# Transformer trunk block: convolution and attention branches, cross attention, gated MLP

A Trainium2 kernel in Tile, and a series of changes to it. Each change is traced through the code, then its result is given.

The kernel runs one block on 512 tokens of width 1024: a normalised input feeds long-convolution, short-convolution and neighbourhood-attention branches, whose gated sum passes an output product, cross attention to 256 memory rows and a gated MLP. Most matrix products stay close to fp32 accuracy by splitting each operand into high and low parts, and `mm3` issues three matmuls per pair into PSUM. PSUM has eight banks in two tags of four, `mm` for products and `aux` for scores, transposes and column norms. SBUF pools open and close on a left and a right stack, and a tile takes its slot at its first write. Dependencies between tiles and the release of slots order the engines; no semaphore is written by hand.

## The inputs

The reference program's inputs, by name, type and shape:

~~~text
x: float32 [1, 512, 1024]
mem: float32 [1, 256, 1024]
norm_gains: float32 [1, 6, 1024]
mem_norm: float32 [1, 1024]
w_in: float32 [1, 1024, 7680]
gate_bias: float32 [1, 3, 1024]
hy_short_w: float32 [1, 3, 1536]
hy_w1: float32 [1, 33, 64]
hy_b1: float32 [1, 64]
hy_w2: float32 [1, 64, 64]
hy_b2: float32 [1, 64]
hy_w3: float32 [1, 64, 2048]
hy_freq: float32 [1, 2, 64]
hy_bias: float32 [1, 2, 512]
na_rpb: float32 [1, 8, 15, 31]
sc_conv_w: float32 [1, 3, 512]
w_branch: float32 [1, 3, 512, 1024]
w_out: float32 [1, 1024, 1024]
xa_wq: float32 [1, 1024, 1024]
xa_wkv: float32 [1, 1024, 2048]
xa_wo: float32 [1, 1024, 1024]
ffn_up: float32 [1, 1024, 5632]
ffn_conv: float32 [1, 3, 5632]
ffn_down: float32 [1, 2816, 1024]
~~~

## The kernel

This version passes the check below. Parts that the changes do not touch are left out, as marked.

~~~python
from contextlib import ExitStack
import concourse.bass as bass
from concourse import mybir
F32 = mybir.dt.float32
F32R = mybir.dt.float32r
ACT = mybir.ActivationFunctionType
ALU = mybir.AluOpType
AX = mybir.AxisListType
PSUM = bass.MemoryType.PSUM
P = 128
L = 512
D = 1024
M = 256
KD = D // P
CH = 512
FF = 2816
KF = FF // P
EPS = 1e-6
PI = 3.1415925
G0, G2, G4, GM = 0, 8, 16, 24
GB = 32
HYW = GB + 24
SCW = HYW + 36
FFW = SCW + 12
NCOL = FFW + 132
def f(ap):
    return ap.bitcast(F32)
def rev(ap):
    pat = [list(q) for q in ap.ap]
    step, n = pat[-1]
    pat[-1] = [-step, n]
    return bass.AP(ap.tensor, ap.offset + (n - 1) * step, pat)
def shaped(ap, offset, *dims):
    return bass.AP(ap.tensor, ap.offset + offset, [list(ap.ap[0])] + [list(q) for q in dims])
class Trunk:
    def __init__(self, ctx, tc, d, dump=None):
        self.ctx, self.tc, self.nc, self.d = ctx, tc, tc.nc, d
        self.dump = dump or (lambda *a: None)
        self.blocks, self.share = 0, 0
        self.base = ctx.enter_context(tc.tile_pool(name="base", bufs=1))
        self.dram = ctx.enter_context(tc.tile_pool(name="scratch", bufs=1, space=bass.MemoryType.DRAM))
        self.psum = ctx.enter_context(tc.tile_pool(name="psum", bufs=1, space=PSUM))
    def pool(self, name, **kw):
        return self.tc.tile_pool(name=name, bufs=1, reuse_waits="tile", **kw)
    def mm_bank(self):
        return self.psum.tile([P, 512], F32, tag="mm", bufs=4, name="mm")
    def aux_bank(self):
        return self.psum.tile([P, 512], F32, tag="aux", bufs=4, name="aux")
    def tmp(self, tag, shape=(P, 512), bufs=2, dtype=F32):
        return self.base.tile(list(shape), dtype, tag=tag, bufs=bufs, name=tag)
    def high(self, out, in_, scale=1.0):
        self.nc.scalar.activation(out=out, in_=in_, func=ACT.Copy, bias=0.0, scale=scale)
    def low(self, out, in_, high, eng=None):
        (eng or self.nc.vector).tensor_tensor(out=out, in0=in_, in1=f(high), op=ALU.subtract)
    def split(self, out_h, out_l, in_):
        self.high(out_h, in_)
        self.low(out_l, in_, out_h)
    def mm3(self, out, a, b, first, last):
        (ah, al), (bh, bl) = a, b
        mm = self.nc.tensor.matmul
        mm(out, ah, bh, start=first, stop=False)
        mm(out, ah, bl, start=False, stop=False)
        mm(out, al, bh, start=False, stop=last)
    def block(self, src):
        b = self.base
        raw = b.tile([P, 1024], F32, tag="wr", bufs=3, name="wr")
        self.nc.sync.dma_start(out=raw[:], in_=src)
        h = b.tile([P, 1024], F32R, tag="wh", bufs=4, name="wh")
        lo = b.tile([P, 1024], F32R, tag="wl", bufs=4, name="wl")
        self.high(h[:], raw[:])
        self.low(lo[:], raw[:], h[:], self.nc.gpsimd if self.turn() else None)
        return h, lo
    def turn(self):
        self.blocks += 1
        return self.share and self.blocks % self.share == 0
    def colvec(self, c):
        return self.cols[:, c : c + 1]
    def constants(self):
        nc, b, d = self.nc, self.base, self.d
        self.cols = b.tile([P, NCOL], F32, name="cols")
        nc.sync.dma_start(out=self.cols[:], in_=d["cols"])
        self.ident = b.tile([P, P], F32, name="ident")
        nc.sync.dma_start(out=self.ident[:], in_=d["ident"])
        self.ones = b.tile([P, P], F32, name="ones")
        nc.vector.memset(self.ones[:], 1.0)
        self.half = b.tile([P, 4], F32, name="half")
        nc.vector.memset(self.half[:], -0.5)
        self.eps = b.tile([P, 1], F32, name="eps")
        nc.vector.memset(self.eps[:], EPS)
    def rstd(self, ssq, n, eng=None):
        nc = self.nc
        r = self.tmp("rstd", (P, 4), bufs=4)
        (eng or nc.gpsimd).tensor_scalar(out=r[:, :n], in0=ssq, scalar1=1.0 / D, scalar2=EPS, op0=ALU.mult, op1=ALU.add)
        q = self.tmp("rstq", (P, 4), bufs=4)
        nc.gpsimd.tensor_tensor(out=q[:, :n], in0=r[:, :n], in1=self.half[:, :n], op=ALU.pow)
        return q
    def norm_columns(self, pool, src, n, gcol, name, keep):
        nc = self.nc
        nt = n // P
        raws, tot = [], None
        for k in range(KD):
            raw = pool.tile([P, n], F32, tag="nc_raw", bufs=KD, name="nc_raw")
            nc.sync.dma_start(out=raw[:], in_=src[:, k, :])
            sq = pool.tile([P, n], F32, tag="nc_sq", bufs=4, name="nc_sq")
            nc.scalar.activation(out=sq[:], in_=raw[:], func=ACT.Square)
            raws.append(raw)
            if k:
                nc.vector.tensor_tensor(out=sq[:], in0=sq[:], in1=tot[:], op=ALU.add)
            tot = sq
        ps = self.aux_bank()
        for j in range(nt):
            nc.tensor.matmul(ps[:, j : j + 1], tot[:, j * P : (j + 1) * P], self.ones[:, 0:1], start=j == 0, stop=j == nt - 1)
        r = self.rstd(ps[:, :nt], nt, nc.vector)
        bc = self.aux_bank()
        dg = pool.tile([P, nt, P], F32, name="diag")
        nc.vector.tensor_tensor(out=dg[:], in0=shaped(self.ident[:], 0, [0, nt], [1, P]), in1=shaped(r[:], 0, [1, nt], [0, P]),
                                op=ALU.mult)
        nc.tensor.matmul(bc[:, :n], self.ones[:], dg[:].rearrange("p a b -> p (a b)"), start=True, stop=True)
        hs, ls = [], []
        for k in range(KD):
            t = pool.tile([P, n], F32, tag="nc_sq", bufs=4, name="nc_t")
            nc.vector.scalar_tensor_tensor(
                out=t[:], in0=raws[k][:], scalar=self.colvec(gcol + k), in1=bc[:, :n], op0=ALU.mult, op1=ALU.mult
            )
            h = keep.tile([P, n], F32R, tag=name + "h", bufs=KD, name=name + "h")
            lo = keep.tile([P, n], F32R, tag=name + "l", bufs=KD, name=name + "l")
            self.split(h[:], lo[:], t[:])
            hs.append(h)
            ls.append(lo)
        return hs, ls
    def project(self, src, x, n=L):
        h, lo = self.block(src)
        ps = self.mm_bank()
        for k in range(KD):
            c = slice(k * P, (k + 1) * P)
            self.mm3(ps[:, :n], (h[:, c], lo[:, c]), (x[0][k][:], x[1][k][:]), k == 0, k == KD - 1)
        return ps
    def conv3(self, out, ps, col):
        nc = self.nc
        w0, w1, w2 = col
        nc.scalar.activation(out=out, in_=ps, func=ACT.Copy, bias=0.0, scale=self.colvec(w1))
        nc.vector.scalar_tensor_tensor(
            out=out[:, 1:L], in0=ps[:, 0 : L - 1], scalar=self.colvec(w0), in1=out[:, 1:L], op0=ALU.mult, op1=ALU.add
        )
        nc.vector.scalar_tensor_tensor(
            out=out[:, 0 : L - 1], in0=ps[:, 1:L], scalar=self.colvec(w2), in1=out[:, 0 : L - 1], op0=ALU.mult, op1=ALU.add
        )
    def sine(self, pool, ps, rows, bcol, fcol, name):
        nc, v = self.nc, self.nc.vector
        a, t, n = (pool.tile([rows, L], F32, tag="sin" + s, bufs=1, name=name) for s in "atn")
# ... lines 151 to 161 left out
    def filter_net(self, pool, keep):
        nc, d = self.nc, self.d
        sm = pool.tile([P, 4], F32, name="hysmall")
        nc.sync.dma_start(out=sm[:], in_=d["hy_small"])
        self.small = sm
        z = pool.tile([33, L], F32, name="z")
        nc.sync.dma_start(out=z[:], in_=d["z"])
        w1 = pool.tile([33, 64], F32, name="w1")
        nc.sync.dma_start(out=w1[:], in_=d["hy_w1"])
        w2 = pool.tile([64, P], F32, name="w2")
# ... lines 172 to 178 left out
        hs = keep.tile([P, L], F32R, name="h2s")
# ... lines 180 to 182 left out
    def filters(self, pool, hs):
        nc, d = self.nc, self.d
        mats = {}
        for n in ("cos", "sin"):
            raw = pool.tile([P, 1024], F32, tag="fraw", bufs=1, name="fraw")
            nc.sync.dma_start(out=raw[:], in_=d["hy_" + n])
            h, lo = (pool.tile([P, 4, 256], F32R, name=n + s) for s in "hl")
            self.split(h[:], lo[:], raw[:].rearrange("p (a b) -> p a b", a=4))
            mats[n] = (h, lo)
        self.kd = self.dram.tile([2, 4, P, 2, 2, 256], F32, name="kd")
        for o in range(2):
            raw = pool.tile([P, 1024], F32, tag="fraw", bufs=1, name="fraw")
            nc.sync.dma_start(out=raw[:], in_=d["hy_w3"][o])
            bias = pool.tile([1, CH], F32, tag="od", bufs=2, name="hybias")
            nc.sync.dma_start(out=bias[:], in_=d["hy_bias"][:, o, :])
            w3a = pool.tile([P, 1024], F32R, name="w3a")
            w3b = pool.tile([P, 1024], F32R, name="w3b")
# ... lines 200 to 204 left out
            for t in range(4):
                dec = pool.tile([P, CH], F32, tag="dec", bufs=2, name="dec")
                nc.sync.dma_start(out=dec[:], in_=d["decay"][:, t, :])
                part = []
                for way in range(2):
# ... lines 210 to 214 left out
                    e = pool.tile([P, CH], F32, tag="hfb%d" % way, bufs=2, name="hfb")
# ... lines 216 to 219 left out
                for n, op in (("a", ALU.add), ("b", ALU.subtract)):
                    s = pool.tile([P, CH], F32, tag="ab" + n, bufs=1, name="ab" + n)
# ... lines 222 to 224 left out
                    h = pool.tile([P, CH], F32R, tag="h" + n, bufs=4, name="h" + n)
                    lo = pool.tile([P, CH], F32R, tag="l" + n, bufs=4, name="l" + n)
                    self.split(h[:], lo[:], s[:])
                    ab[n, t] = (h[:], lo[:])
            for ft in range(2):
                kt = [pool.tile([P, 2, 2, 256], F32, tag="kt", bufs=2, name="kt") for _ in range(2)]
                for ri, (n, m) in enumerate((("a", "cos"), ("b", "sin"))):
# ... lines 232 to 239 left out
                    od = pool.tile([P, CH], F32, tag="od", bufs=2, name="od")
# ... lines 241 to 252 left out
    def hyena_consts(self, pool):
        nc, d = self.nc, self.d
        self.phi = {}
        for n in ("fp", "fm", "ip", "im"):
            raw = self.base.tile([P, 1024], F32, tag="wr", bufs=3, name="wr")
            nc.sync.dma_start(out=raw[:], in_=d["hy_" + n])
            h, lo = (pool.tile([P, 1024], F32R, name=n + s) for s in "hl")
            self.split(h[:], lo[:], raw[:])
            self.phi[n] = (h, lo)
    def hyena_project(self, pool, c, x):
        got = []
        for part in range(3):
            for i in range(2):
                blk = part * 4 + 2 * c + i
                ps = self.project(self.d["w_in"][blk], x)
                t = pool.tile([P, L], F32, tag="vx%d" % part, bufs=4, name="vx%d" % part)
                self.conv3(t[:], ps[:], [HYW + tap * 12 + blk for tap in range(3)])
                got.append(t)
        return got[0:2], got[2:4], got[4:6]
    def long_conv(self, pool, c, o, v, gate):
        nc = self.nc
        sh = pool.tile([P, 4, 256], F32R, tag="sh", bufs=1, name="sh")
        sl = pool.tile([P, 4, 256], F32R, tag="sl", bufs=1, name="sl")
        for i in range(2):
            s = pool.tile([P, 2, 256], F32, tag="sfold", bufs=2, name="sfold")
# ... lines 278 to 287 left out
        for ft in range(4):
            k = pool.tile([P, 2, 256], F32, tag="kst", bufs=5, name="kst")
# ... lines 290 to 301 left out
            a, b = (pool.tile([P, 2, 256], F32, tag="cm" + s, bufs=2, name="cm" + s) for s in "ab")
            nc.vector.tensor_tensor(out=a[:], in0=pm3, in1=k[:], op=ALU.mult)
            nc.vector.tensor_tensor(out=b[:], in0=pm3, in1=shaped(k[:], 256, [-256, 2], [1, 256]), op=ALU.mult)
            y = pool.tile([P, 2, 256], F32, tag="cy", bufs=2, name="cy")
            nc.gpsimd.tensor_tensor(out=y[:, 0, :], in0=a[:, 0, :], in1=a[:, 1, :], op=ALU.subtract)
            nc.vector.tensor_tensor(out=y[:, 1, :], in0=b[:, 0, :], in1=b[:, 1, :], op=ALU.add)
            h = pool.tile([P, 2, 256], F32R, tag="yh", bufs=4, name="yh")
            lo = pool.tile([P, 2, 256], F32R, tag="yl", bufs=4, name="yl")
# ... lines 310 to 312 left out
        for i in range(2):
# ... lines 314 to 323 left out
            ws = pool.tile([P, 256], F32, tag="ws", bufs=2, name="ws")
            self.high(ws[:], uw[:, 256:512])
            y = pool.tile([P, 512], F32, tag="yc", bufs=2, name="yc")
# ... lines 327 to 329 left out
    def short_conv(self, pool, x):
        nc = self.nc
        out = []
        for i in range(4):
            pc = self.project(self.d["w_in"][28 + i], x)
            cg = pool.tile([P, L], F32, tag="scc", bufs=1, name="scc")
            self.high(cg[:], pc[:])
            px = self.project(self.d["w_in"][32 + i], x)
            cx = pool.tile([P, L], F32, tag="scx", bufs=1, name="scx")
            nc.vector.tensor_tensor(out=cx[:], in0=px[:], in1=cg[:], op=ALU.mult)
            t = pool.tile([P, L], F32, tag="sct", bufs=1, name="sct")
            self.conv3(t[:], cx[:], [SCW + tap * 4 + i for tap in range(3)])
            pb = self.project(self.d["w_in"][24 + i], x)
            y = pool.tile([P, L], F32, tag="yc", bufs=4, name="yc")
# ... lines 344 to 346 left out
    BASES = (0, 8, 24, 32)
    def values(self, pool, x):
# ... lines 349 to 358 left out
        vd = self.dram.tile([8, 64, CH], F32, name="vd")
        for j in range(4):
            t = pool.tile([P, CH], F32, tag="npt", bufs=2, name="vraw")
# ... lines 362 to 364 left out
        for b in range(4):
            for j in range(2):
                t = pool.tile([P, CH], F32, tag="v", bufs=8, name="v")
# ... lines 368 to 370 left out
    def natten(self, pool, yp, x):
        nc, d = self.nc, self.d
        mask = pool.tile([P, 3, 32], F32, name="mask")
# ... lines 374 to 376 left out
        for hp in range(4):
            pq = self.project(d["w_in"][12 + hp], x)
            qs = []
            for e in range(2):
                own, oth = slice(64 * e, 64 * e + 64), slice(64 - 64 * e, 128 - 64 * e)
                qa = pool.tile([P, L], F32R, tag="qa", bufs=4, name="qa")
# ... lines 383 to 389 left out
            for e in range(2):
                own, oth = slice(64 * e, 64 * e + 64), slice(64 - 64 * e, 128 - 64 * e)
                ka = pool.tile([P, L], F32R, tag="ka", bufs=4, name="ka")
                kb = pool.tile([P, L], F32R, tag="kb", bufs=4, name="kb")
# ... lines 394 to 401 left out
            for e in range(2):
                h = 2 * hp + e
                g = pool.tile([P, 8, 48], F32, tag="rpb", bufs=2, name="rpb")
# ... lines 405 to 407 left out
                for i, x0 in enumerate((16, 8, 0)):
                    t = pool.tile([P, 8, 32], F32, tag="gm%d" % i, bufs=2, name="gm")
# ... lines 410 to 413 left out
                for bp in range(2):
# ... lines 415 to 421 left out
                    s = pool.tile([P, 2, 256], F32, tag="nas", bufs=2, name="nas")
                    for i in range(2):
                        b = 2 * bp + i
                        nc.vector.scalar_tensor_tensor(
                            out=s[:, i, :].rearrange("p (r c) -> p r c", r=8),
                            in0=ps[:, i * 256 : (i + 1) * 256].rearrange("p (r c) -> p r c", r=8),
                            scalar=0.125, in1=gm[(0, 1, 1, 2)[b]][:], op0=ALU.mult, op1=ALU.add,
                        )
                    self.softmax(pool, s, s, 1.0)
# ... lines 431 to 433 left out
                    pt = pool.tile([P, 512], F32, tag="npt", bufs=2, name="npt")
                    (self.high if bp else nc.vector.tensor_copy)(pt[:], tr[:])
                    for i in range(2):
                        b = 2 * bp + i
                        for j in range(2):
                            nc.tensor.matmul(
                                po[64 * e : 64 * e + 64, b * P : (b + 1) * P], v[b, j][:, h * 64 : (h + 1) * 64],
                                pt[:, (2 * i + j) * P : (2 * i + j + 1) * P],
                                start=b == 0 and j == 0, stop=b == 3 and j == 1,
                            )
            hi, lo = (yp.tile([P, L], F32R, tag="yb" + q, bufs=4, name="yb" + q) for q in "hl")
            src = shaped(po[:], 7 * 16 + 15, [128, 4], [-16, 8], [-1, 16])
            nat = [[16, 4], [64, 8], [1, 16]]
            self.high(shaped(hi[:], 0, *nat), src)
            self.low(shaped(lo[:], 0, *nat), src, shaped(hi[:], 0, *nat))
            out.append((hi[:], lo[:]))
        return out
    def softmax(self, pool, out, s, scale):
        nc = self.nc
        nm, sm, rs = (self.tmp("smx" + q, (P, 2), bufs=4) for q in "msr")
        nc.vector.tensor_reduce(out=nm[:], in_=s[:], axis=AX.X, op=ALU.max, negate=True)
        if scale != 1.0:
            nc.vector.tensor_scalar(out=nm[:], in0=nm[:], scalar1=scale, scalar2=None, op0=ALU.mult)
        for i in range(2):
            nc.scalar.activation(out=out[:, i, :], in_=s[:, i, :], func=ACT.Exp, bias=nm[:, i : i + 1], scale=scale,
                                 accum_out=sm[:, i : i + 1])
        nc.vector.reciprocal(out=rs[:], in_=sm[:])
        for i in range(2):
            nc.vector.tensor_scalar(out=out[:, i, :], in0=out[:, i, :], scalar1=rs[:, i : i + 1], scalar2=1.0,
                                    op0=ALU.mult, op1=ALU.mult)
    def split_tiles(self, pool, name, ys):
        out = []
        for y in ys:
            h, lo = (pool.tile([P, L], F32R, tag=name + q, bufs=4, name=name + q) for q in "hl")
            self.split(h[:], lo[:], y[:])
            out.append((h[:], lo[:]))
        return out
    def gate(self, pool, b, dt, x, tag, bufs):
        ps = self.project(self.d["w_in"][36 + 8 * b + dt], x)
        g = pool.tile([P, L], F32, tag=tag, bufs=bufs, name=tag)
        self.nc.scalar.activation(out=g[:], in_=ps[:], func=ACT.Sigmoid, bias=self.colvec(GB + 8 * b + dt), scale=1.0)
        return g
    def branch(self, w, i, y):
        ps = self.mm_bank()
        for k in range(4):
            c = slice(i * 512 + k * P, i * 512 + (k + 1) * P)
            self.mm3(ps[:], (w[0][:, c], w[1][:, c]), y[k], k == 0, k == 3)
        return ps
    def merge_first(self, pool, dp, x, ya, yc):
# ... lines 483 to 490 left out
        for i in range(2):
            ps = self.branch(w, i, yc)
            nc.vector.tensor_tensor(out=gc[i][:], in0=ps[:], in1=gc[i][:], op=ALU.mult)
            nc.gpsimd.tensor_tensor(out=gs[i][:], in0=gs[i][:], in1=gc[i][:], op=ALU.add)
        gb = [self.gate(pool, 1, 2 * dp + i, x, "gmid", 4) for i in range(2)]
        return gs, gb
    def merge_last(self, mp, dp, first, yb):
# ... lines 498 to 501 left out
        for i in range(2):
            ps = self.branch(w, i, yb)
            nc.vector.tensor_tensor(out=gb[i][:], in0=ps[:], in1=gb[i][:], op=ALU.mult)
            nc.vector.tensor_tensor(out=gs[i][:], in0=gs[i][:], in1=gb[i][:], op=ALU.add)
            h, lo = (mp.tile([P, L], F32R, tag="m" + q, bufs=KD, name="m" + q) for q in "hl")
            self.split(h[:], lo[:], gs[i][:])
            out.append((h, lo))
        return out
    def token_product(self, wres, src, lhs, gain, gain2, ht, between=None):
        w = {}
        late = None
        for kp in range(4):
            w[0, kp] = self.block(src[0, kp])
        for kp in range(4):
            raw = self.base.tile([P, 1024], F32, tag="wr", bufs=3, name="wr")
            self.nc.sync.dma_start(out=raw[:], in_=src[1, kp])
            h, lo = (wres.tile([P, 1024], F32R, tag="wres" + q, bufs=4, name="wres") for q in "hl")
            self.split(h[:], lo[:], raw[:])
            w[1, kp] = (h, lo)
        for j in range(4):
            js = slice(j * P, (j + 1) * P)
            banks = []
            for n in range(2):
                ps = self.mm_bank()
                for k in range(KD):
                    c = slice((k % 2) * 512, (k % 2 + 1) * 512)
                    self.mm3(ps[:], tuple(q[:, js] for q in lhs[k]), tuple(q[:, c] for q in w[n, k // 2]), k == 0, k == KD - 1)
                banks.append(ps)
            if j == 0 and between:
                between()
            if late is not None:
                self.turn_tile(j - 1, late, ht)
            self.post_norm(j, banks, gain)
            late = self.pre_norm(j, gain2)
        return lambda: self.turn_tile(3, late, ht)
    def gain(self, i):
        g = self.res.tile([P, D], F32, tag="gb", bufs=2, name="gb")
        self.nc.sync.dma_start(out=g[:], in_=self.d["gains"][i].partition_broadcast(P))
        return g
    def square_sum(self, acc, in_, junk):
        self.nc.scalar.activation(out=junk, in_=in_, func=ACT.Square, accum_out=acc)
    def rstd_sqrt(self, ssq, rest=None):
        nc, v = self.nc, self.nc.vector
        bias = self.eps[:, 0:1]
        if rest is not None:
            e = self.tmp("rste", (P, 1), bufs=4)
            v.tensor_scalar(out=e[:], in0=rest, scalar1=1.0 / D, scalar2=EPS, op0=ALU.mult, op1=ALU.add)
            bias = e[:]
        q = self.tmp("rstr", (P, 1), bufs=4)
        nc.scalar.activation(out=q[:], in_=ssq, func=ACT.Sqrt, bias=bias, scale=1.0 / D)
        m = self.tmp("rstm", (P, 1), bufs=4)
        v.tensor_scalar(out=m[:], in0=ssq, scalar1=1.0 / D, scalar2=bias, op0=ALU.mult, op1=ALU.add)
        r = self.tmp("rsto", (P, 1), bufs=4)
        v.reciprocal(out=r[:], in_=q[:])
        v.scalar_tensor_tensor(out=q[:], in0=r[:], scalar=r[:, 0:1], in1=m[:], op0=ALU.mult, op1=ALU.mult)
        v.tensor_scalar(out=q[:], in0=q[:], scalar1=-0.5, scalar2=1.5, op0=ALU.mult, op1=ALU.add)
        v.tensor_tensor(out=r[:], in0=r[:], in1=q[:], op=ALU.mult)
        return r
    def post_norm(self, j, banks, gain):
        nc = self.nc
        acc = self.tmp("ssqp", (P, 2), bufs=4)
        t = self.res.tile([P, D], F32, tag="nt", bufs=2, name="nt")
        for n in range(2):
            self.square_sum(acc[:, n : n + 1], banks[n][:], t[:, n * 512 : (n + 1) * 512])
        r = self.rstd_sqrt(acc[:, 1:2], acc[:, 0:1])
        for n in range(2):
            c = slice(n * 512, (n + 1) * 512)
            nc.vector.scalar_tensor_tensor(out=t[:, c], in0=banks[n][:], scalar=r[:, 0:1], in1=gain[:, c],
                                           op0=ALU.mult, op1=ALU.mult)
        nc.vector.tensor_tensor(out=self.xr[j][:], in0=self.xr[j][:], in1=t[:], op=ALU.add)
    def pre_norm(self, j, gain):
        x = self.xr[j]
        acc = self.tmp("ssqx", (P, 1), bufs=4)
        t = self.res.tile([P, D], F32, tag="nt", bufs=2, name="nt")
        self.square_sum(acc[:], x[:], t[:])
        r = self.rstd_sqrt(acc[:])
        self.nc.vector.scalar_tensor_tensor(out=t[:], in0=x[:], scalar=r[:, 0:1], in1=gain[:], op0=ALU.mult, op1=ALU.mult)
        return t
    def turn_tile(self, j, t, ht):
        js = slice((j % 2) * P, (j % 2 + 1) * P)
        h, lo = ht[j // 2]
        for q in range(2):
            tr = self.aux_bank()
            for k in range(4):
                c = q * 512 + k * P
                self.nc.tensor.transpose(tr[:, k * P : (k + 1) * P], t[:, c : c + P], self.ident[:])
            t3 = tr[:].rearrange("p (a b) -> p a b", a=4)
            self.split(h[:, 4 * q : 4 * q + 4, js], lo[:, 4 * q : 4 * q + 4, js], t3)
    def halves(self, pool, name):
        return [tuple(pool.tile([P, KD, 256], F32R, tag=name + q, bufs=2, name=name + q) for q in "hl") for i in range(2)]
    def project_half(self, ps, w, ht, i):
        for k in range(KD):
            c = slice(k * P, (k + 1) * P)
            self.mm3(ps[:, i * 256 : (i + 1) * 256], tuple(q[:, c] for q in w), tuple(q[:, k, :] for q in ht[i]),
                     i == 0 and k == 0, i == 1 and k == KD - 1)
    def keys(self, kv, mem, tiles):
        km = []
        for kt in tiles:
            ps = self.project(self.d["xa_wk"][kt], mem, M)
            h, lo = (kv.tile([P, M], F32R, tag="km" + q, bufs=KD, name="km") for q in "hl")
            self.split(h[:], lo[:], ps[:, :M])
            km.append((h[:], lo[:]))
        return km
    def memory_values(self, vm, mem, n):
        banks = [self.mm_bank() for _ in range(2)]
        for kp in range(4):
            h, lo = self.block(self.d["xa_wv"][n, kp])
            for kk in range(2):
                k = 2 * kp + kk
                c = slice(kk * 512, (kk + 1) * 512)
                for j in range(2):
                    js = slice(j * P, (j + 1) * P)
                    self.mm3(banks[j][:], (mem[0][k][:, js], mem[1][k][:, js]), (h[:, c], lo[:, c]), k == 0, k == KD - 1)
        c = slice(n * 512, (n + 1) * 512)
        for j in range(2):
            self.split(vm[j][0][:, c], vm[j][1][:, c], banks[j][:])
    def query(self, pool, ht, kt):
        w = self.block(self.d["xa_wq"][kt])
        ps = self.mm_bank()
        for i in range(2):
            self.project_half(ps, w, ht, i)
        h, lo = (pool.tile([P, L], F32R, tag="qo" + s, bufs=10, name="xq") for s in "hl")
        self.split(h[:], lo[:], ps[:])
        return h, lo
    def scores(self, pool, h, q, km):
        out = []
        for tp in range(2):
            ps = self.aux_bank()
            for i in range(2):
                js = slice((2 * tp + i) * P, (2 * tp + i + 1) * P)
                for kk in range(2):
                    kt = 2 * h + kk
                    self.mm3(ps[:, i * 256 : (i + 1) * 256], tuple(s[:, js] for s in q[kt]), km[kt],
                             i == 0 and kk == 0, i == 1 and kk == 1)
            s = pool.tile([P, 2, 256], F32, tag="xas", bufs=4, name="xas")
            self.softmax(pool, s, ps[:].rearrange("p (a b) -> p a b", a=2), 0.0625)
            out.append(s)
        return out
    def turn_scores(self, pool, ss):
        pt = []
        for j in range(2):
            tr = self.aux_bank()
            for i in range(4):
                self.nc.tensor.transpose(tr[:, i * P : (i + 1) * P], ss[i // 2][:, i % 2, j * P : (j + 1) * P], self.ident[:])
            hi, lo = (pool.tile([P, L], F32R, tag="pt" + s, bufs=2, name="pt") for s in "hl")
            self.split(hi[:], lo[:], tr[:])
            pt.append((hi[:], lo[:]))
        return pt
    def attended(self, pool, h, pt, vm):
        out = []
        for v in range(2):
            c = slice(h * 256 + v * P, h * 256 + (v + 1) * P)
            ps = self.mm_bank()
            for j in range(2):
                self.mm3(ps[:], tuple(s[:, c] for s in vm[j]), pt[j], j == 0, j == 1)
            hi, lo = (pool.tile([P, L], F32R, tag="qo" + s, bufs=10, name="o") for s in "hl")
            self.split(hi[:], lo[:], ps[:])
            out.append((hi, lo))
        return out
    AHEAD = 4
    def mlp_up(self, tp, ap, ht, last):
        nc, d = self.nc, self.d
        order = [i + KF * s for i in range(KF) for s in range(2)]
        pend = []
        for c in order[: self.AHEAD]:
            w = self.block(d["ffn_up"][c])
            ps = self.mm_bank()
            self.project_half(ps, w, ht, 0)
            pend.append((w, ps))
        last()
        act = []
        for n, c in enumerate(order):
            if n < self.AHEAD:
                w, ps = pend[n]
            else:
                w = self.block(d["ffn_up"][c])
                ps = self.mm_bank()
                self.project_half(ps, w, ht, 0)
            self.project_half(ps, w, ht, 1)
            val = n % 2
            u = tp.tile([P, L], F32, tag="u%d" % val, bufs=2, name="u")
            self.conv3(u[:], ps[:], [FFW + tap * 44 + c for tap in range(3)])
            if not val:
                nc.scalar.activation(out=u[:], in_=u[:], func=ACT.Gelu_apprx_tanh)
                g = u
            else:
                nc.vector.tensor_tensor(out=u[:], in0=u[:], in1=g[:], op=ALU.mult)
                h, lo = (ap.tile([P, L], F32R, tag="act" + q, bufs=KF, name="act") for q in "hl")
                self.split(h[:], lo[:], u[:])
                act.append((h, lo))
        return act
    LATE = 6
    def mlp_down(self, yp, act):
        nc, d = self.nc, self.d
        gain = self.gain(5)
        acc = [self.tmp("ssqp", (P, 2), bufs=4) for _ in range(4)]
        ys = [yp.tile([P, 512], F32, tag="y0", bufs=4, name="y0") for _ in range(4)]
        for n in range(2):
            banks = [self.mm_bank() for _ in range(4)]
            ws = []
            def one(j, k):
                c = slice((k % 2) * 512, (k % 2 + 1) * 512)
                js = slice(j * P, (j + 1) * P)
                self.mm3(banks[j][:], tuple(q[:, js] for q in act[k]), tuple(q[:, c] for q in ws[k // 2]), k == 0, k == KF - 1)
            late = self.LATE if n else 0
            for kp in range(KF // 2):
                ws.append(self.block(d["ffn_down"][n, kp]))
                for k in (2 * kp, 2 * kp + 1):
                    if k < KF - late:
                        for j in range(4):
                            one(j, k)
            for j in range(4):
                for k in range(KF - late, KF):
                    one(j, k)
                t = yp.tile([P, 512], F32, tag="y1", bufs=3, name="y1")
                self.square_sum(acc[j][:, n : n + 1], banks[j][:], t[:])
                if not n:
                    nc.vector.tensor_tensor(out=ys[j][:], in0=banks[j][:], in1=gain[:, 0:512], op=ALU.mult)
                    continue
                r = self.rstd_sqrt(acc[j][:, 1:2], acc[j][:, 0:1])
                x = self.xr[j]
                rows = slice(j * P, (j + 1) * P)
                nc.vector.scalar_tensor_tensor(out=x[:, 0:512], in0=ys[j][:], scalar=r[:, 0:1], in1=x[:, 0:512],
                                               op0=ALU.mult, op1=ALU.add)
                nc.sync.dma_start(out=d["out"][rows, 0:512], in_=x[:, 0:512])
                nc.vector.scalar_tensor_tensor(out=t[:], in0=banks[j][:], scalar=r[:, 0:1], in1=gain[:, 512:D],
                                               op0=ALU.mult, op1=ALU.mult)
                nc.vector.tensor_tensor(out=x[:, 512:D], in0=x[:, 512:D], in1=t[:], op=ALU.add)
                nc.sync.dma_start(out=d["out"][rows, 512:D], in_=x[:, 512:D])
    def go(self):
        tc, nc, d = self.tc, self.nc, self.d
        right, left = ExitStack(), ExitStack()
        def on_right(name):
            return right.enter_context(self.pool(name, side="right"))
        def on_left(name):
            return left.enter_context(self.pool(name))
        hp = on_right("ht")
        sc = on_left("short")
        hy = on_left("hyena")
        with self.pool("net") as pm:
            hs = self.filter_net(pm, hp)
            self.constants()
            with self.pool("norm1") as pn:
                x = self.norm_columns(pn, d["xt"], L, G0, "ht", hp)
        got = [self.hyena_project(hy, 0, x)]
        with self.pool("filters") as pf:
            self.filters(pf, hs)
        got.append(self.hyena_project(hy, 1, x))
        v, x1, x2 = zip(*got)
        with self.pool("spectral") as sp:
            self.hyena_consts(sp)
            for c in range(2):
# ... lines 754 to 756 left out
            yc = self.short_conv(sc, x)
        yp = on_right("y")
        ya = self.split_tiles(yp, "ya", [x2[c][i] for c in range(2) for i in range(2)])
        yc = self.split_tiles(yp, "yc", yc)
        left.close()
        gp = on_right("gates")
        with self.pool("natten") as na:
            yb = self.natten(na, yp, x)
        mp = on_left("merged")
        first, merged = [], []
        for step in range(6):
            if step >= 2:
                merged += self.merge_last(mp, step - 2, first[step - 2], yb)
            if step < 4:
                first.append(self.merge_first(gp, step, x, ya, yc))
        right.close()
        self.res = on_right("residual")
        self.xr = []
        for j in range(4):
            t = self.res.tile([P, D], F32, tag="xr", bufs=4, name="xr")
            nc.sync.dma_start(out=t[:], in_=d["x"][j * P : (j + 1) * P, :])
            self.xr.append(t)
        inner, h_pool = ExitStack(), ExitStack()
        hpool = h_pool.enter_context(self.pool("h", side="right"))
        h2 = self.halves(hpool, "h")
        mpool = inner.enter_context(self.pool("memn", side="right"))
        g1, g2 = self.gain(1), self.gain(2)
        mem = []
        def memory_norm():
            with self.pool("memnorm") as mn:
                mem.extend(self.norm_columns(mn, d["memt"], M, GM, "mn", mpool))
        with self.pool("wres") as wres:
            last = self.token_product(wres, d["w_out"], merged, g1, g2, h2, memory_norm)
        left.close()
        kv_pool = ExitStack()
        kv = kv_pool.enter_context(self.pool("kv"))
        km = self.keys(kv, mem, range(4))
        last()
        km += self.keys(kv, mem, range(4, 8))
        vm = [tuple(kv.tile([P, D], F32R, name="vm%d%s" % (j, q)) for q in "hl") for j in range(2)]
        for n in range(2):
            self.memory_values(vm, mem, n)
        for j in range(4):
            self.dump("x1%d" % j, self.xr[j])
        inner.close()
        qp = inner.enter_context(self.pool("queries", side="right"))
        q, ss, pt, o = [], {}, {}, []
        for h in range(6):
            if h < 4:
                q += [self.query(qp, h2, 2 * h + i) for i in range(2)]
            if 2 <= h:
                o += self.attended(qp, h - 2, pt[h - 2], vm)
            if 1 <= h < 5:
                pt[h - 1] = self.turn_scores(qp, ss[h - 1])
            if h < 4:
                ss[h] = self.scores(qp, h, q, km)
        kv_pool.close()
        h3 = self.halves(hpool, "h")
        g3, g4 = self.gain(3), self.gain(4)
        with self.pool("wres2") as wres:
            last = self.token_product(wres, d["xa_wo"], o, g3, g4, h3)
        inner.close()
        for j in range(4):
            self.dump("x2%d" % j, self.xr[j])
        ap = on_left("act")
        with self.pool("up") as tp:
            act = self.mlp_up(tp, ap, h3, last)
        h_pool.close()
        with self.pool("down") as yp:
            self.mlp_down(yp, act)
        left.close()
        right.close()
def host(a):
    import math
    import numpy as np
    f32 = np.float32
    c = np.ascontiguousarray
    def fcols(w):
        k, n = w.shape
        return c(w.reshape(k // P, P, n // P, P).transpose(2, 1, 0, 3).reshape(n // P, P, k))
    def trows(w):
        k, n = w.shape
        return c(w.reshape(k // 256, 2, P, n // 512, 512).transpose(3, 0, 2, 1, 4).reshape(n // 512, k // 256, P, 1024))
    def vec(v):
        return v.reshape(-1, P).T
# ... lines 842 to 846 left out
    ins["w_branch"] = c(br.reshape(4, 3, P, 1024))
    ins["w_out"] = trows(a["w_out"][0])
    ins["xa_wq"] = fcols(a["xa_wq"][0])
    ins["xa_wk"] = fcols(a["xa_wkv"][0][:, :D])
# ... lines 851 to 855 left out
    ins["x"] = c(x)
    ins["xt"] = c(x.T.reshape(KD, P, L).transpose(1, 0, 2))
    ins["memt"] = c(a["mem"][0].T.reshape(KD, P, M).transpose(1, 0, 2))
    g = a["norm_gains"][0]
    ins["gains"] = c(g)
# ... lines 861 to 864 left out
    order = np.concatenate([np.arange(0, 256, 2), np.arange(256, 512, 2), np.arange(1, 256, 2), np.arange(257, 512, 2)])
    t = (np.arange(L, dtype=f32) / f32(L - 1))[:, None]
    w = f32(2.0 * math.pi) * np.arange(L, dtype=f32)[:, None] / f32(L)
    fr = np.linspace(1e-4, 15, 16, dtype=f32)[None, :]
    ang = (fr * w).astype(np.float64)
    z = np.concatenate([t, np.cos(ang), -np.sin(ang)], axis=-1).astype(f32)
# ... lines 871 to 892 left out
    ins["na_rpb"] = c(np.stack([rpb[:, :, i : i + 48] for i in range(16)], axis=1).reshape(-1))
    back = 15 - np.arange(16)[:, None]
    at = np.arange(32)[None, :]
    mask = []
    for b, base in ((0, 0), (1, 8), (3, 32)):
        first = np.clip(16 * b + back - 8, 0, 48) - base
        mask.append(np.where((at >= first) & (at < first + 16), 0.0, -1e30).astype(f32))
    ins["na_mask"] = c(np.tile(np.stack(mask, axis=1), (8, 1, 1)))
    ins["ident"] = np.eye(P, dtype=f32)
    return ins
def kernel(**inputs):
    import concourse.bacc as _bacc
    import concourse.tile as _tile
    import numpy as _np
    from concourse.bass_utils import run_bass_kernel_spmd as _run
    arrays = host({k: _np.asarray(v) for k, v in inputs.items()})
    nc = _bacc.Bacc("TRN2", target_bir_lowering=False, num_devices=1)
    d = {n: nc.dram_tensor("in_" + n, v.shape, F32, kind="ExternalInput").ap() for n, v in arrays.items()}
    d["out"] = nc.dram_tensor("out", (L, D), F32, kind="ExternalOutput").ap()
# ... lines 912 to 916 left out
~~~

## The check

Each version is built for the chip and then run in the instruction-level simulator with its race detector on. The run must end, and the outputs must be finite and agree with the reference within bounds. A version can fail by a data race (a PSUM bank conflict among them), a semaphore race, a deadlock, NaN or inf, wrong values, a read of memory that it has not written, or a refusal by the build. The simulator fills memory that was never written with NaN and refuses most reads of bytes that still belong to an earlier tile. Tile gives a tile its slot at its first write; tiles of one tag take their slots in the order in which the code first writes them, while other ready work may be reordered; a deadlock over slots is found when the kernel is built.

## Change 1, to the kernel above

~~~diff
--- before.py
+++ after.py
@@ -527,8 +527,6 @@
                     c = slice((k % 2) * 512, (k % 2 + 1) * 512)
                     self.mm3(ps[:], tuple(q[:, js] for q in lhs[k]), tuple(q[:, c] for q in w[n, k // 2]), k == 0, k == KD - 1)
                 banks.append(ps)
-            if j == 0 and between:
-                between()
             if late is not None:
                 self.turn_tile(j - 1, late, ht)
             self.post_norm(j, banks, gain)
@@ -541,21 +539,16 @@
     def square_sum(self, acc, in_, junk):
         self.nc.scalar.activation(out=junk, in_=in_, func=ACT.Square, accum_out=acc)
     def rstd_sqrt(self, ssq, rest=None):
-        nc, v = self.nc, self.nc.vector
+        nc = self.nc
         bias = self.eps[:, 0:1]
         if rest is not None:
             e = self.tmp("rste", (P, 1), bufs=4)
-            v.tensor_scalar(out=e[:], in0=rest, scalar1=1.0 / D, scalar2=EPS, op0=ALU.mult, op1=ALU.add)
+            nc.vector.tensor_scalar(out=e[:], in0=rest, scalar1=1.0 / D, scalar2=EPS, op0=ALU.mult, op1=ALU.add)
             bias = e[:]
         q = self.tmp("rstr", (P, 1), bufs=4)
         nc.scalar.activation(out=q[:], in_=ssq, func=ACT.Sqrt, bias=bias, scale=1.0 / D)
-        m = self.tmp("rstm", (P, 1), bufs=4)
-        v.tensor_scalar(out=m[:], in0=ssq, scalar1=1.0 / D, scalar2=bias, op0=ALU.mult, op1=ALU.add)
-        r = self.tmp("rsto", (P, 1), bufs=4)
-        v.reciprocal(out=r[:], in_=q[:])
-        v.scalar_tensor_tensor(out=q[:], in0=r[:], scalar=r[:, 0:1], in1=m[:], op0=ALU.mult, op1=ALU.mult)
-        v.tensor_scalar(out=q[:], in0=q[:], scalar1=-0.5, scalar2=1.5, op0=ALU.mult, op1=ALU.add)
-        v.tensor_tensor(out=r[:], in0=r[:], in1=q[:], op=ALU.mult)
+        r = self.tmp("rstq", (P, 4), bufs=4)
+        nc.vector.reciprocal(out=r[:, 0:1], in_=q[:])
         return r
     def post_norm(self, j, banks, gain):
         nc = self.nc
@@ -781,13 +774,11 @@
         h2 = self.halves(hpool, "h")
         mpool = inner.enter_context(self.pool("memn", side="right"))
         g1, g2 = self.gain(1), self.gain(2)
-        mem = []
-        def memory_norm():
-            with self.pool("memnorm") as mn:
-                mem.extend(self.norm_columns(mn, d["memt"], M, GM, "mn", mpool))
         with self.pool("wres") as wres:
-            last = self.token_product(wres, d["w_out"], merged, g1, g2, h2, memory_norm)
+            last = self.token_product(wres, d["w_out"], merged, g1, g2, h2)
         left.close()
+        with self.pool("memnorm") as mn:
+            mem = self.norm_columns(mn, d["memt"], M, GM, "mn", mpool)
         kv_pool = ExitStack()
         kv = kv_pool.enter_context(self.pool("kv"))
         km = self.keys(kv, mem, range(4))
~~~

The change drops the refinement step from `rstd_sqrt`, returns a reciprocal in a `rstq` tile, and runs the memory `norm_columns` after `token_product` instead of inside it. Two things are to be checked: whether the unrefined `Sqrt` and reciprocal keep the outputs within bounds, and whether `memnorm` takes its bytes only after the accesses to `wres` and `merged` have finished.

The removed lines computed r·(1.5 − 0.5·r²·m), with m the same `ssq` / D + bias that the `Sqrt` activation receives. That is a Newton step towards 1/sqrt(m); the function stays 1/sqrt(m) without it. The Trainium skill, page "ScalarE: Activation LUTs", measures `Sqrt` at up to 58 ULP on [1,2), about 7e-6 relative. Five such factors scale a token's row: two in each `token_product` and one in `mlp_down`. `EPS` keeps m positive, so the reciprocal is finite. If the other binades are alike, only rounding at parts per million moves. The `rstq` tile has the shape that `rstd` gives it, and the callers read only `r[:, 0:1]`, the column written.

`wres` tiles and `merged` are read by the `mm3` calls of the four j passes, all issued before the `with` ends and before `left.close()`. Of tiles written before it runs, the returned lambda reads only `late`, an `nt` tile of `residual`, and `self.ident`. A tile's release depends on all its accessors, so the first DMA into `nc_raw` waits for those of the matmuls that read the bytes it takes. `memnorm` needs 8 + 4 + 1 = 13 KiB of the 64 KiB given back. `mem` is filled in `mpool`, opened earlier, before `keys` reads it.

Verdict: it passes the check.

Result: the version passed the check.

## Change 2, to the kernel above

~~~diff
--- before.py
+++ after.py
@@ -668,7 +668,6 @@
             ps = self.mm_bank()
             self.project_half(ps, w, ht, 0)
             pend.append((w, ps))
-        last()
         act = []
         for n, c in enumerate(order):
             if n < self.AHEAD:
@@ -718,7 +717,9 @@
                 if not n:
                     nc.vector.tensor_tensor(out=ys[j][:], in0=banks[j][:], in1=gain[:, 0:512], op=ALU.mult)
                     continue
-                r = self.rstd_sqrt(acc[j][:, 1:2], acc[j][:, 0:1])
+                tot = self.tmp("ssqt", (P, 1), bufs=4)
+                nc.gpsimd.tensor_tensor(out=tot[:], in0=acc[j][:, 0:1], in1=acc[j][:, 1:2], op=ALU.add)
+                r = self.rstd(tot[:], 1)
                 x = self.xr[j]
                 rows = slice(j * P, (j + 1) * P)
                 nc.vector.scalar_tensor_tensor(out=x[:, 0:512], in0=ys[j][:], scalar=r[:, 0:1], in1=x[:, 0:512],
~~~

The change removes the `last()` call from `mlp_up` and computes the final scale in `mlp_down` with a summed `ssqt` tile and `rstd`. Two things are to be checked: whether every operand that `rstd` hands to `gpsimd` lies in SBUF and is written, and whether every column of `ht[1]` that `project_half` reads in `mlp_up` has been written by `turn_tile`.

`tot` and the `ssqp` tile `acc[j]` come from `self.base`, so both lie in SBUF. `square_sum` writes column 0 of `acc[j]` at n = 0 and column 1 at n = 1, before the `gpsimd` addition reads both. `rstd(tot[:], 1)` then touches one column of its two tiles and of `self.half`, and the caller reads `r[:, 0:1]`. This place holds.

`turn_tile` fills 128 of 256 columns of `ht[j // 2]`. The loop of `token_product` calls it for tiles 0, 1 and 2; tile 3 exists only in `lambda: self.turn_tile(3, late, ht)`. `mlp_up` receives that as `last` and no longer calls it, so columns 128 to 255 of `ht[1]` are never written.

Of `ht`, the four early blocks read only `ht[0]`, which is complete. At n = 0, `self.project_half(ps, w, ht, 1)` reads `q[:, k, :]`, all 256 columns. The tag has two slots, both used before by `h2`, so half of what is read still belongs to an `h2` tile. On a chip, tokens 384 to 511 would take stale values.

Verdict: it reads memory that it has not written, or goes out of bounds.

Result: the version read memory that it had not written, or went out of bounds.

~~~text
RuntimeError: Attempt to read data for sbuf tensor hh_6371 (id: 1059) accessed memory that's potentially conflicting with
  - hh_4553 (line 591, 
~~~

## Change 3, to the kernel above

~~~diff
--- before.py
+++ after.py
@@ -549,13 +549,8 @@
             bias = e[:]
         q = self.tmp("rstr", (P, 1), bufs=4)
         nc.scalar.activation(out=q[:], in_=ssq, func=ACT.Sqrt, bias=bias, scale=1.0 / D)
-        m = self.tmp("rstm", (P, 1), bufs=4)
-        v.tensor_scalar(out=m[:], in0=ssq, scalar1=1.0 / D, scalar2=bias, op0=ALU.mult, op1=ALU.add)
-        r = self.tmp("rsto", (P, 1), bufs=4)
-        v.reciprocal(out=r[:], in_=q[:])
-        v.scalar_tensor_tensor(out=q[:], in0=r[:], scalar=r[:, 0:1], in1=m[:], op0=ALU.mult, op1=ALU.mult)
-        v.tensor_scalar(out=q[:], in0=q[:], scalar1=-0.5, scalar2=1.5, op0=ALU.mult, op1=ALU.add)
-        v.tensor_tensor(out=r[:], in0=r[:], in1=q[:], op=ALU.mult)
+        r = self.tmp("rstq", (P, 4), bufs=4)
+        nc.vector.reciprocal(out=r[:, 0:1], in_=q[:])
         return r
     def post_norm(self, j, banks, gain):
         nc = self.nc
~~~

The change removes the refinement step from `rstd_sqrt`, which now returns the reciprocal of the `Sqrt` result in column 0 of a `rstq` tile. Two things are to be checked: whether the callers read only the written column of a `rstq` tile whose slot is still theirs, and whether the unrefined value keeps the outputs within bounds.

`nc.vector.reciprocal(out=r[:, 0:1], in_=q[:])` writes column 0 only, and `post_norm`, `pre_norm` and `mlp_down` each read `r[:, 0:1]`. The tag also serves `rstd`, whose tile has the same shape: there `q[:, :n]` is written, and `norm_columns` reads `nt` = n columns, four for the tokens and two for the memory. A slot of the four frees after its readers. The readers in `post_norm`, `pre_norm` and `mlp_down` need only banks, `gain`, `self.xr[j]` and an `nt`, `ys` or `y1` tile, all written before `r` is, so no holder waits for a later `rstq` tile. The memory norm's tile, first written before that of `post_norm(0)`, leads only to its own `diag`. No unwritten column is read and no circle forms.

With r = (1 + e)/sqrt(m), the removed step returned (1 − 1.5e²)/sqrt(m) to leading order, so leaving it out restores the single error e. The Trainium skill, page "ScalarE: Activation LUTs", gives `Sqrt` at most 58 ULP on [1,2): 58 · 2^-23 is about 7e-6. Five such factors meet a token's row, and `EPS` keeps each finite. If the other binades are alike, the outputs keep their values up to rounding of that size.

Verdict: it passes the check.

Result: the version passed the check.

## Change 4, on top of change 1

~~~diff
--- before.py
+++ after.py
@@ -507,7 +507,7 @@
             self.split(h[:], lo[:], gs[i][:])
             out.append((h, lo))
         return out
-    def token_product(self, wres, src, lhs, gain, gain2, ht, between=None):
+    def token_product(self, wres, src, lhs, gain, gain2, ht):
         w = {}
         late = None
         for kp in range(4):
@@ -581,7 +581,7 @@
             t3 = tr[:].rearrange("p (a b) -> p a b", a=4)
             self.split(h[:, 4 * q : 4 * q + 4, js], lo[:, 4 * q : 4 * q + 4, js], t3)
     def halves(self, pool, name):
-        return [tuple(pool.tile([P, KD, 256], F32R, tag=name + q, bufs=2, name=name + q) for q in "hl") for i in range(2)]
+        return [tuple(pool.tile([P, KD, 256], F32R, name=name + q + str(i)) for q in "hl") for i in range(2)]
     def project_half(self, ps, w, ht, i):
         for k in range(KD):
             c = slice(k * P, (k + 1) * P)
~~~

The change removes the unused `between` parameter from `token_product` and gives each tile in `halves` its own name in place of a shared two-slot tag. Two things are to be checked: whether each `h3` tile gets its slot only after `query` has finished reading the `h2` tile there, and whether both calls of `token_product` match the new signature.

Without `tag=`, a tile's name serves as its tag, and `self.pool` sets `bufs=1`. The two calls `self.halves(hpool, "h")` therefore produce the same four tags, `hh0`, `hl0`, `hh1` and `hl1`, with one 8 KiB slot each, 32 KiB in all. The last reads of `h2` are the `project_half` matmuls of `query` for kt = 7. The first write of `h3` is `turn_tile(0, late, ht)` in pass j = 1 of the second `token_product`. Its `late` comes from banks that sum over all eight tiles of `o`; `o[6]` and `o[7]` come from `pt[3]`, that from `ss[3]`, and that from `q[6]` and `q[7]`; `q[7]` is the split result of those very matmuls. Every reader of `h2` is finished before `h3` needs a slot, and no reader waits on `h3`.

The signature is now `wres, src, lhs, gain, gain2, ht`. The calls pass `wres, d["w_out"], merged, g1, g2, h2` and `wres, d["xa_wo"], o, g3, g4, h3`, six arguments each. In the version it starts from, the body no longer names `between`, so nothing refers to the missing parameter.

Verdict: it passes the check.

Result: the version passed the check.

## Change 5, on top of change 4

~~~diff
--- before.py
+++ after.py
@@ -613,7 +613,7 @@
         ps = self.mm_bank()
         for i in range(2):
             self.project_half(ps, w, ht, i)
-        h, lo = (pool.tile([P, L], F32R, tag="qo" + s, bufs=10, name="xq") for s in "hl")
+        h, lo = (pool.tile([P, L], F32R, tag="xq" + s, bufs=KD, name="xq") for s in "hl")
         self.split(h[:], lo[:], ps[:])
         return h, lo
     def scores(self, pool, h, q, km):
@@ -636,7 +636,7 @@
             tr = self.aux_bank()
             for i in range(4):
                 self.nc.tensor.transpose(tr[:, i * P : (i + 1) * P], ss[i // 2][:, i % 2, j * P : (j + 1) * P], self.ident[:])
-            hi, lo = (pool.tile([P, L], F32R, tag="pt" + s, bufs=2, name="pt") for s in "hl")
+            hi, lo = (pool.tile([P, L], F32R, tag="pt" + s, bufs=4, name="pt") for s in "hl")
             self.split(hi[:], lo[:], tr[:])
             pt.append((hi[:], lo[:]))
         return pt
@@ -647,7 +647,7 @@
             ps = self.mm_bank()
             for j in range(2):
                 self.mm3(ps[:], tuple(s[:, c] for s in vm[j]), pt[j], j == 0, j == 1)
-            hi, lo = (pool.tile([P, L], F32R, tag="qo" + s, bufs=10, name="o") for s in "hl")
+            hi, lo = (pool.tile([P, L], F32R, tag="o" + s, bufs=KD, name="o") for s in "hl")
             self.split(hi[:], lo[:], ps[:])
             out.append((hi, lo))
         return out
@@ -769,9 +769,8 @@
             t = self.res.tile([P, D], F32, tag="xr", bufs=4, name="xr")
             nc.sync.dma_start(out=t[:], in_=d["x"][j * P : (j + 1) * P, :])
             self.xr.append(t)
-        inner, h_pool = ExitStack(), ExitStack()
-        hpool = h_pool.enter_context(self.pool("h", side="right"))
-        h2 = self.halves(hpool, "h")
+        inner = ExitStack()
+        h2 = self.halves(inner.enter_context(self.pool("h2", side="right")), "h2")
         mpool = inner.enter_context(self.pool("memn", side="right"))
         g1, g2 = self.gain(1), self.gain(2)
         with self.pool("wres") as wres:
@@ -779,43 +778,39 @@
         left.close()
         with self.pool("memnorm") as mn:
             mem = self.norm_columns(mn, d["memt"], M, GM, "mn", mpool)
-        kv_pool = ExitStack()
-        kv = kv_pool.enter_context(self.pool("kv"))
+        kv = on_left("kv")
         km = self.keys(kv, mem, range(4))
         last()
         km += self.keys(kv, mem, range(4, 8))
         vm = [tuple(kv.tile([P, D], F32R, name="vm%d%s" % (j, q)) for q in "hl") for j in range(2)]
-        for n in range(2):
-            self.memory_values(vm, mem, n)
+        self.memory_values(vm, mem, 0)
         for j in range(4):
             self.dump("x1%d" % j, self.xr[j])
+        qp = on_left("queries")
+        q, ss, pt, o = [], [], [], []
+        for h in range(4):
+            q += [self.query(qp, h2, 2 * h + i) for i in range(2)]
+            ss.append(self.scores(qp, h, q, km))
+        self.memory_values(vm, mem, 1)
         inner.close()
-        qp = inner.enter_context(self.pool("queries", side="right"))
-        q, ss, pt, o = [], {}, {}, []
-        for h in range(6):
-            if h < 4:
-                q += [self.query(qp, h2, 2 * h + i) for i in range(2)]
-            if 2 <= h:
-                o += self.attended(qp, h - 2, pt[h - 2], vm)
-            if 1 <= h < 5:
-                pt[h - 1] = self.turn_scores(qp, ss[h - 1])
-            if h < 4:
-                ss[h] = self.scores(qp, h, q, km)
-        kv_pool.close()
-        h3 = self.halves(hpool, "h")
+        op = inner.enter_context(self.pool("attended", side="right"))
+        for h in range(4):
+            pt = self.turn_scores(op, ss[h])
+            o += self.attended(op, h, pt, vm)
+        left.close()
+        h3 = self.halves(on_left("h3"), "h3")
         g3, g4 = self.gain(3), self.gain(4)
         with self.pool("wres2") as wres:
             last = self.token_product(wres, d["xa_wo"], o, g3, g4, h3)
         inner.close()
         for j in range(4):
             self.dump("x2%d" % j, self.xr[j])
-        ap = on_left("act")
-        with self.pool("up") as tp:
+        ap = on_right("act")
+        with self.pool("up", side="right") as tp:
             act = self.mlp_up(tp, ap, h3, last)
-        h_pool.close()
+        left.close()
         with self.pool("down") as yp:
             self.mlp_down(yp, act)
-        left.close()
         right.close()
 def host(a):
     import math
~~~

The change moves the attention pools between sides, gives queries and outputs separate tags, and runs all `scores` calls before the first `turn_scores`. Two things are to be checked: whether the `attended` pool takes its bytes only after the last reads of `h2` and `mem`, and whether every score tile can obtain one of four `xas` slots while `turn_scores` can still obtain an `aux` bank.

`inner` holds the pools `h2` and `memn`. The eight `query` calls and `self.memory_values(vm, mem, 1)`, the last readers of each, stand before `inner.close()`, and `attended` opens after it. A tile's release depends on all its accessors, so the new pool's bytes wait for those reads. They need `xq` slots, eight for eight, the `vm` tiles, weight blocks and `mm` banks, none of which waits for an `xas` slot, so they finish. This place holds.

`scores` makes two `xas` tiles per head, eight before the first `turn_scores`, while the tag has four slots. Heads 0 and 1 take all four. Those tiles are last read by the transposes in `turn_scores`.

Each `scores` bank is read by the `Exp` activations of `softmax`, which write the `xas` tile, so a bank cannot be released before its tile has a slot. Head 2 fills two `aux` banks and head 3 two more: four of four. `turn_scores(op, ss[0])` needs a fifth `aux` tile, and code order puts its first write behind those four. The banks wait for `xas`, `xas` waits for the transposes, and the transposes wait for a bank: none of the three can move.

Verdict: it deadlocks.

Result: the version deadlocked.

~~~text
DeadlockException: Deadlock detected!
Tile gb_9477 (needed by I-9478, InstDMACopy from kernel.py::537) is waiting for a slot of tag 'gb' (without tag= or offset=, a tile's tag is its name) of pool 'residual' (bufs=2); all of that tag's slots are held by gb_6341, gb_6343.
Tile xas_5888 (needed by I-5894, InstActivation from kernel.py::458) is waiting for a slot of tag 'xas' (without tag= or offset=, a tile's tag is its name) of pool 'queries' (bufs=4); all of that tag's slots are held by xas_5556, xas_5580, xas_5722, xas_5746.
Tile aux_6172 (needed by I-6173, InstMatmult from kernel.py::638) is waiting for a slot of tag 'aux' (without tag= or offset=, a tile's tag is its name) of pool 'psum' (bufs=4); all of that tag's slots are held by aux_5875, aux_5899, aux_6041, aux_6065.
[cut]
~~~
